# A change to a kernel

A Trainium2 kernel in Tile. Each change is traced through the code before it is run; then its result is given, and at the end why.

## The inputs

From the reference program:

~~~python
D_MODEL = 2048
BATCH = 1
SEQ = 512
DEPTH = 1
GRID_W = 64
CTX_LEN = 256
EPS = 1e-6
NEG_INF = -1e30
CONV_CH = D_MODEL // 4
CONV_K = 31
NA_HEADS = 16
NA_HD = D_MODEL // 32
NA_DIM = NA_HEADS * NA_HD
NA_KH_MAX = 8
NA_KW = 16
NA_QB = 16
NA_KB = 32
HG_HEADS = 4
HG_DK = D_MODEL // 16
HG_DV = HG_DK
HG_DIM = HG_HEADS * HG_DK
HG_CHUNK = 64
MIX_DIM = CONV_CH + NA_DIM + HG_DIM
OFF_NA = 2 * CONV_CH
OFF_HG = OFF_NA + 3 * NA_DIM
IN_DIM = OFF_HG + 5 * HG_DIM
N_GROUPS = 4
EXP_PER_GROUP = 8
N_EXPERTS = N_GROUPS * EXP_PER_GROUP
TOP_K = 2
D_EXPERT = D_MODEL // 4
MOE_BLOCK = 128
kernel_name = "hybrid_conv_natten_hgrn2_hmoe_dit"
_drawn_inputs = setup_inputs
def setup_inputs(seed: int = 0) -> dict:
    key = jax.random.key(seed)
    ks = jax.random.split(key, 26)
    f32 = jnp.float32
    D = D_MODEL
    inv = D ** -0.5
    def nrm(k, shape, s):
        return jax.random.normal(k, shape, f32) * s
    return {
        "x": nrm(ks[0], (BATCH, SEQ, D), 1.0),
        "c": nrm(ks[1], (BATCH, D), 1.0),
        "ctx": nrm(ks[2], (BATCH, CTX_LEN, D), 1.0),
        "c_ctx": nrm(ks[3], (D,), 1.0),
        "w_ada": nrm(ks[4], (DEPTH, D, 6 * D), 0.5 * inv),
        "b_ada": nrm(ks[5], (DEPTH, 6 * D), 0.02),
        "g_mix": 1.0 + nrm(ks[6], (DEPTH, D), 0.02),
        "g_ffn": 1.0 + nrm(ks[7], (DEPTH, D), 0.02),
        "w_in": nrm(ks[8], (DEPTH, D, IN_DIM), inv),
        "conv_w": nrm(ks[9], (DEPTH, CONV_K, CONV_CH), CONV_K ** -0.5),
        "conv_b": nrm(ks[10], (DEPTH, CONV_CH), 0.02),
        "conv_ln_g": 1.0 + nrm(ks[11], (DEPTH, CONV_CH), 0.02),
        "conv_ln_b": nrm(ks[12], (DEPTH, CONV_CH), 0.02),
        "na_rpb": nrm(ks[13], (DEPTH, NA_HEADS, 2 * NA_KH_MAX - 1, 2 * NA_KW - 1), 0.1),
        "hgrn_lb": nrm(ks[14], (DEPTH, 2, HG_DIM), 0.5),
        "hgrn_norm_g": 1.0 + nrm(ks[15], (DEPTH, HG_DIM), 0.02),
        "w_out": nrm(ks[16], (DEPTH, MIX_DIM, D), MIX_DIM ** -0.5),
        "w_router_group": nrm(ks[17], (DEPTH, D, N_GROUPS), inv),
        "b_router_group": nrm(ks[18], (DEPTH, N_GROUPS), 0.01),
        "w_router_expert": nrm(ks[19], (DEPTH, D, N_EXPERTS), inv),
        "b_router_expert": nrm(ks[20], (DEPTH, N_EXPERTS), 0.01),
        "w_exp_gate": nrm(ks[21], (DEPTH, N_EXPERTS, D, D_EXPERT), inv),
        "w_exp_up": nrm(ks[22], (DEPTH, N_EXPERTS, D, D_EXPERT), inv),
        "w_exp_down": nrm(ks[23], (DEPTH, N_EXPERTS, D_EXPERT, D), D_EXPERT ** -0.5),
        "g_final": 1.0 + nrm(ks[24], (D,), 0.02),
    }
def setup_inputs(seed=0):
    import zlib
    import numpy as np
    out = dict(_drawn_inputs(seed))
    spreads = {}
    factors = {'ctx': 2.679,
     'b_ada': 2.992,
     'g_mix': 8.0,
     'g_ffn': 4.912,
     'conv_b': 33.758,
     'conv_ln_g': 24.355,
     'conv_ln_b': 23.146,
     'na_rpb': 8.0,
     'hgrn_norm_g': 8.0,
     'b_router_group': 7.736,
     'b_router_expert': 8.0,
     'g_final': 8.318}
    for name, (base, spread) in spreads.items():
        noise = np.random.default_rng([zlib.crc32(name.encode()), seed]).standard_normal(out[name].shape)
        drawn = base * np.exp(spread * noise) if base else spread * noise
        out[name] = jnp.asarray(drawn.astype(out[name].dtype))
    for name, factor in factors.items():
        out[name] = (out[name] * factor).astype(out[name].dtype)
    return out
~~~

## The kernel

This version passes the check below. Parts that the changes do not touch are left out, as marked.

~~~python
from collections import deque
from contextlib import ExitStack
import concourse.bass as bass
import concourse.tile as tile
from concourse import mybir
from concourse._compat import with_exitstack
F32 = mybir.dt.float32
F32R = mybir.dt.float32r
BF16 = mybir.dt.bfloat16
U8 = mybir.dt.uint8
AF = mybir.ActivationFunctionType
ALU = mybir.AluOpType
AX = mybir.AxisListType
PSUM = bass.MemoryType.PSUM
P = 128
D = 2048
KT = D // P
T = 512
L = 256
S = T + L
ROWS = 8
CK = 31
HC = 4
NHEAD = 16
NE = 32
NL = 4 + NE
CAP = 64
EPS = 1e-6
RUN = 265
AHEAD = 20
NSTART = 6
LEAD = 2
SUMS = (3, 6, 9)
BUDGET, ATTN, MOST = 0.7, 1.0, 3
NW = 6
SPLITS = {0: (4,), 1: (5,), 2: (6, 7), 4: (8,), 5: (9,), 6: (10, 11), 8: (12,), 9: (13,), 10: (14,), 11: (15,)}
STEPS = (0, 3, 3, 2, 2, 1, 1, 1, 1, 1, 1, 0, 0)
FIRST = (6, 4, 4, 2)
BOTH = ("k", "v", "zf", "zb", "i")
HEAD = ("zf", "zb", "i", "hq", "g")
MIX_ORDER = [0, 1, 2, 3, 12, 13, 14, 15, 4, 5, 6, 7, 8, 9, 10, 11]
@with_exitstack
def hybrid_block_kernel(ctx: ExitStack, tc: tile.TileContext, I, out):
# ... lines 44 to 46 left out
    const = ctx.enter_context(tc.tile_pool(name="const", bufs=1))
    psum = ctx.enter_context(tc.tile_pool(name="psum", bufs=4, space=PSUM))
    def mmbank(name):
        return psum.tile([P, 512], F32, name=name, tag="mm")
    def bank(name):
        return psum.tile([P, 512], F32, name=name, tag="bg")
    s_work, s_x = (ctx.enter_context(ExitStack()) for _ in range(2))
    slab = ctx.enter_context(tc.tile_pool(name="slab", bufs=1))
    work = s_work.enter_context(tc.tile_pool(name="work", bufs=1))
    xpool = s_x.enter_context(tc.tile_pool(name="xpool", bufs=1, side="right"))
    vec = work.tile([P, I["vec"].shape[1]], F32, name="vec")
    nc.sync.dma_start(vec, I["vec"])
    cf = const.tile([P, 256], F32, name="cf")
    nc.sync.dma_start(cf, I["cf"])
    onesc = work.tile([P, P], F32, name="onesc")
    nc.gpsimd.memset(onesc, 1.0 / 512)
    ident = cf[:, 0:128]
    ones = cf[:, 128:256]
    c_in = vec[:, 0:32].rearrange("p (k t) -> p k t", t=2)
    b_ada = vec[:, 32:128]
    g_mix = vec[:, 128:144]
    g_ffn = vec[:, 144:160]
# ... lines 69 to 74 left out
    strips = vec[:, 302:306]
    sc = work.tile([P, KT, 2], F32, name="sc")
    nc.scalar.activation(sc, c_in, AF.Silu)
    mods = const.tile([P, 6, KT, 2], F32, name="mods")
    warm = const.tile([P, 1], F32, name="warm")
    def table(f):
        nc.scalar.activation(warm, ones[:, 0:1], f)
    table(AF.Ln)
    def rsqrt_newton(dst, v, r):
        nc.vector.scalar_tensor_tensor(v, v, -0.5, r, op0=ALU.mult, op1=ALU.mult)
        nc.vector.tensor_mul(v, v, r)
        nc.vector.scalar_tensor_tensor(dst, v, 1.5, r, op0=ALU.add, op1=ALU.mult)
    def t2(name, dtype=F32, shape=None):
        return work.tile(shape or [P, 512], dtype, name=name, tag="t2", bufs=27)
    def t1(name, dtype=F32, shape=None):
        return work.tile(shape or [P, 256], dtype, name=name, tag="t1", bufs=7)
    def raw(name, shape=None):
        return slab.tile(shape or [P, 512], F32, name=name, tag="raw", bufs=6)
    def small(name, w=1):
        return work.tile([P, w], F32, name=name, tag=f"s{w}", bufs=8)
    def split_tiles(n):
        return [slab.tile([P, n], F32R, name=name, tag=name, bufs=2) for name in ("wh", "wl")]
    def split(w, n=512, scale=None):
        wh, wl = split_tiles(n)
        if scale:
            nc.scalar.mul(wh, w, scale)
            nc.vector.scalar_tensor_tensor(wl, w, scale, wh.bitcast(F32), op0=ALU.mult, op1=ALU.subtract)
        else:
            nc.scalar.copy(wh, w)
            nc.vector.tensor_sub(wl, w, wh.bitcast(F32))
        return wh, wl
    cs = work.tile([P, KT, 32], F32, name="cs", tag="bias", bufs=2)
# ... lines 107 to 117 left out
    def head_load():
# ... lines 119 to 122 left out
        else:
            if q == 1:
                w = raw("w_ada")
            elif q in (0, 4):
                w = work.tile([P, 512], F32, name="w_ada", tag="kx", bufs=4)
# ... lines 128 to 131 left out
    def head_get(*key):
        while seq and (len(here) < AHEAD or key not in here):
            head_load()
        return here.pop(key)
# ... lines 136 to 145 left out
    xh = xpool.tile([P, KT, S], F32R, name="xh")
    xl = xpool.tile([P, KT, S], F32R, name="xl")
    def head_mm(k, q, acc):
        w = head_get("ada", k, q)
        for i in range(2):
            kt = 2 * q + i
            g = kt % 4
            nc.tensor.matmul(acc[32 * g:32 * g + 32, 0:256], cs[:, kt, :], w[:, 256 * i:256 * i + 256],
                             start=kt < 4, stop=kt >= KT - 4, tile_position=(0, 32 * g))
    def head_mods(k, a_s):
        pm = bank("pm")
        nc.tensor.matmul(pm[:, 0:2], a_s[:, 0:128], sel, start=True, stop=True)
        nc.tensor.matmul(pm[:, 2:4], a_s[:, 128:256], sel, start=True, stop=True)
        t = small("m2", 2)
        nc.vector.tensor_scalar(t, pm[:, 0:2], b_ada[:, 16 + k:17 + k], 1.0, op0=ALU.add, op1=ALU.add)
        nc.vector.tensor_scalar(mods[:, 1, k, :], pm[:, 2:4], b_ada[:, k:k + 1], None, op0=ALU.add)
        nc.vector.tensor_scalar(mods[:, 0, k, :], t, g_mix[:, k:k + 1], None, op0=ALU.mult)
    def modulated(k):
        x_t, a, b = xs[k], mods[:, 0, k, 0:1], mods[:, 1, k, 0:1]
        nc.scalar.activation(xh[:, k, 0:T], x_t, AF.Identity, bias=b, scale=a)
        nc.vector.tensor_scalar(x_t, x_t, a, b, op0=ALU.mult, op1=ALU.add)
        nc.vector.tensor_sub(xl[:, k, 0:T], x_t, xh[:, k, 0:T].bitcast(F32))
    def product(po, h, l, mh_, ml_, first, last):
        nc.tensor.matmul(po, h, mh_, start=first, stop=False)
        nc.tensor.matmul(po, h, ml_, start=False, stop=False)
        nc.tensor.matmul(po, l, mh_, start=False, stop=last)
    ps0 = {}
    wst = {}
    def start_product(k, u):
        if k == 0:
            ps0[u] = (mmbank if u < 4 else bank)(f"p_start{u}")
        wh, wl = wst[k, u // 3]
        sl = slice(128 * (u % 3), 128 * (u % 3) + 128)
        product(ps0[u], wh[:, sl], wl[:, sl], xh[:, k, 0:T], xl[:, k, 0:T], k == 0, k == KT - 1)
    def run(q, n):
        for _ in range(min(n, len(q))):
            q.popleft()()
# ... lines 183 to 188 left out
    def head_rows(k):
        acc = bank("acc")
        for q in range(8):
            head_mm(k, q, acc)
        a_s = t1("a_s")
        nc.scalar.copy(a_s, acc[:, 0:256])
        return a_s
    def head_tile(k):
        nc.vector.tensor_mul(xs[k], xs[k], rstd)
        for half in range(2):
            wst[k, half] = split(head_get("st", k, half)[:, 0:384], 384)
# ... lines 200 to 210 left out
    def context():
        acc = None
        for j, x_t in enumerate(xcs):
            sq = t2("sq", shape=[P, 2, L])
            nc.scalar.activation(sq, x_t, AF.Square)
            if j:
                nc.gpsimd.tensor_tensor(acc, acc, sq, op=ALU.add)
            else:
                acc = sq
            if j % 4 == 3:
                yield 0.1
        yield 0.1
        yield 0.0
        ssc = bank("ssc")
        for j in range(2):
            nc.tensor.matmul(ssc[:, 0:L], ones, acc[:, j], start=j == 0, stop=j == 1)
        v, r = t1("v1"), t1("r1")
        nc.vector.tensor_scalar(v, ssc[:, 0:L], 1.0 / D, EPS, op0=ALU.mult, op1=ALU.add)
        yield 0.3
        nc.scalar.activation(r, v, AF.Ln)
        nc.scalar.activation(r, r, AF.Exp, scale=-0.5)
        yield 0.1
        rsqrt_newton(r, v, r)
        yield 1.0
        rows = r[:, None, :].to_broadcast([P, 2, L])
        for j in range(LEAD + 8):
            if j < 8:
                nc.gpsimd.tensor_tensor(xcs[j], xcs[j], rows, op=ALU.mult)
            j -= LEAD
            if j < 0:
                continue
            for i in range(2):
                k, x_t = 2 * j + i, xcs[j][:, i]
                nc.scalar.activation(x_t, x_t, AF.Identity, bias=mods[:, 1, k, 1:2], scale=mods[:, 0, k, 1:2])
            h, l = (t[:, 2 * j:2 * j + 2, T:S] for t in (xh, xl))
            nc.scalar.copy(h, xcs[j])
            nc.gpsimd.tensor_tensor(l, xcs[j], h.bitcast(F32), op=ALU.subtract)
            yield 0.0
    cmask = work.tile([P, 3, 256], BF16, name="cmask")
    lmask = work.tile([P, 8, P], U8, name="lmask")
    for v in range(3):
        m = t1("cm")
        nc.sync.dma_start(m, I["cmask"][:, v])
        nc.gpsimd.tensor_copy(cmask[:, v], m)
    for v in range(0, 8, 4):
        m = t2("lm", shape=[P, 4, P])
        nc.sync.dma_start(m, I["lmask"][:, v:v + 4])
        nc.gpsimd.tensor_copy(lmask[:, v:v + 4], m)
    mix = {}
    taps = deque()
    stages = deque()
    mod_ops = deque()
    def step(n=1):
        cost, rest = 0.0, []
        for _ in range(n):
            while stages:
                try:
                    y = next(stages[0])
                    cost += y if isinstance(y, float) else 0.2
                    if callable(y):
                        cost += 0.8
                        rest.append(y)
                    break
                except StopIteration:
                    stages.popleft()
        return cost, rest
    def rest_of_mods():
        loads = deque()
        def load(j, kt):
            w = raw("w_ada2")
            nc.sync.dma_start(w, I["w_ada2"][j, :, kt])
            loads.append(w)
        seq = [(j, kt) for j in range(16) for kt in range(KT)]
        ahead = iter(seq)
        accs = {}
        def one(j, kt):
            nxt = next(ahead, None)
            if nxt:
                load(*nxt)
            if kt == 0:
                accs[j] = t2("m_acc")
                nc.vector.tensor_scalar(accs[j], loads.popleft(), sc[:, kt, 0:1], None, op0=ALU.mult)
            else:
                nc.vector.scalar_tensor_tensor(accs[j], loads.popleft(), sc[:, kt, 0:1], accs[j],
                                               op0=ALU.mult, op1=ALU.add)
        def total(j):
            a = accs.pop(j)
            sums = bank("sums")
            for i in range(4):
                nc.tensor.matmul(sums[32 * i:32 * i + 32, 0:128], ones[:, 0:32], a[:, cc(i)], start=True, stop=True,
                                 tile_position=(0, 32 * i))
            rows = t1("rows", shape=[P, 128])
            nc.scalar.copy(rows, sums[:, 0:128])
            yield
            pm = bank("pm")
            nc.tensor.matmul(pm[:, 0:4], rows, strips, start=True, stop=True)
            yield
            which, k0 = j // 4, 4 * (j % 4)
            m = mods[:, 2 + which, k0:k0 + 4, 0]
            nc.vector.tensor_tensor(m, pm[:, 0:4], b_ada[:, 32 + 16 * which + k0:36 + 16 * which + k0], op=ALU.add)
            if which == 2:
                nc.vector.tensor_scalar(m, m, 1.0, None, op0=ALU.add)
                nc.vector.tensor_mul(m, m, g_ffn[:, k0:k0 + 4])
        def first():
            load(*next(ahead))
            load(*next(ahead))
        mod_ops.append(first)
        sums = None
        for j, kt in seq:
            mod_ops.append(lambda j=j, kt=kt: one(j, kt))
            if j and kt in SUMS:
                mod_ops.append(sums)
            if kt == KT - 1:
                sums = lambda g=total(j): next(g, None)
        mod_ops.extend([sums] * 3)
    def conv_in(j, pa_, pg):
        hp = t2("hp")
        nc.scalar.activation(hp, pg, AF.Sigmoid)
        nc.vector.tensor_mul(hp, pa_, hp)
        mix[j] = t2(f"mix{j}")
        def tap(k):
            d = k - CK // 2
            if d == 0:
                nc.vector.tensor_scalar(mix[j], hp, conv_w[:, j, k:k + 1], conv_b[:, j:j + 1], op0=ALU.mult, op1=ALU.add)
                return
            o, i = slice(max(0, -d), T - max(0, d)), slice(max(0, d), T - max(0, -d))
            nc.vector.scalar_tensor_tensor(mix[j][:, o], hp[:, i], conv_w[:, j, k:k + 1], mix[j][:, o],
                                           op0=ALU.mult, op1=ALU.add)
        for k in [CK // 2] + [k for k in range(CK) if k != CK // 2]:
            taps.append(lambda k=k: tap(k))
    def conv_norm(calm):
        tot = t2("ctot")
        for j in range(3):
            nc.gpsimd.tensor_tensor(tot, mix[j + 1], tot if j else mix[0], op=ALU.add)
        yield
        yield
        mu = bank("mu")
        nc.tensor.matmul(mu, onesc, tot, start=True, stop=True)
        yield
        sqs = []
        for j in range(4):
            nc.vector.tensor_tensor(mix[j], mix[j], mu, op=ALU.subtract)
            sqs.append(t2("csq"))
            nc.scalar.activation(sqs[j], mix[j], AF.Square)
# ... lines 355 to 358 left out
        yield
        var = bank("var")
        nc.tensor.matmul(var, onesc, sqs[0], start=True, stop=True)
        yield
        v, r = t2("rs_v"), t2("rs_r")
        nc.vector.tensor_scalar(v, var, 1.0, EPS, op0=ALU.mult, op1=ALU.add)
        nc.scalar.activation(r, v, AF.Ln)
        yield
        nc.scalar.activation(r, r, AF.Exp, scale=-0.5)
# ... lines 368 to 377 left out
    def chunks(t):
        return t.rearrange("p (c t) -> p c t", t=P)
    def cc(c):
        return slice(128 * c, 128 * c + 128)
    def gate_of(pz, pzc):
        f, fc, k, kc = t2("f"), t1("fc"), t2("k"), t1("kc")
        nc.scalar.activation(f, pz, AF.Sigmoid)
        nc.scalar.activation(k, pz, AF.Sigmoid, scale=-1.0)
        nc.scalar.activation(fc, pzc[:, 0:L], AF.Sigmoid)
        nc.scalar.activation(kc, pzc[:, 0:L], AF.Sigmoid, scale=-1.0)
        return f, fc, k, kc
    def context_key(d, fc, kc):
        w = t1("wc")
        a, b = (w[:, L - 2::-1], fc[:, L - 1:0:-1]) if d == 0 else (w[:, 1:L], fc[:, 0:L - 1])
        e = L - 1 if d == 0 else 0
        nc.gpsimd.memset(w[:, e:e + 1], 1.0)
        nc.vector.tensor_tensor_scan(a, b, b, 1.0, op0=ALU.mult, op1=ALU.min)
        nc.vector.tensor_mul(w, w, kc)
        return w
    def gate_in(d, pz, pzc):
        f, fc, k, kc = gate_of(pz, pzc)
        return f, k, context_key(d, fc, kc)
    def copy_in(ps):
        v, vc = t2("iv"), t1("ivc")
        nc.scalar.copy(v, ps[0])
        nc.scalar.copy(vc, ps[1][:, 0:L])
        return v, vc
    def silu_in(pz, name):
        r = t2(name)
        nc.scalar.activation(r, pz, AF.Silu)
        return r
    def hgrn(h, z, vals, q, g):
# ... lines 410 to 414 left out
        A = t2("A")
        X, lv = {}, {}
        def end(d, m):
            return m - 1 if d == 0 else 0
# ... lines 419 to 434 left out
            def rest():
                for d in range(2):
                    n, f, e = near[d], 1 - near[d], end(d, m)
                    nc.vector.tensor_mul(v4(pp[d])[:, :, n], v4(pp[d])[:, :, n],
                                         v4(pp[d])[:, :, f, e:e + 1].to_broadcast(shp))
            return rest
        def products(b, keys, queries, other=0):
            for c in range(4):
                for j in range(2):
                    s_, t_ = 128 * c + 64 * j, 128 * c + 64 * (j ^ other)
                    nc.tensor.matmul(b[64 * j:64 * j + 64, t_:t_ + 64], keys[:, s_:s_ + 64], queries[:, t_:t_ + 64],
                                     start=True, stop=True, tile_position=(0, 64 * j))
        def quarter(t, j, i):
            return t[64 * j:64 * j + 64, :, 64 * i:64 * i + 64]
        def take(b, l):
            for j in range(2):
                if l == 6:
                    nc.scalar.copy(quarter(chunks(A), j, 1 - j), quarter(chunks(b), j, 1 - j))
                    continue
                mk = quarter(lmask, j, j)[:, l:l + 1].to_broadcast([64, 4, 64])
                to, new = quarter(chunks(A), j, j), quarter(chunks(b), j, j)
                if l == 0:
                    nc.vector.tensor_tensor(to, new, mk, op=ALU.mult)
                else:
                    nc.vector.copy_predicated(to, mk, new)
        def level_mm(l):
            b = lv[l] = bank("lv")
            products(b, *X.pop(l), l == 6)
        def level_take(l):
            take(lv.pop(l), l)
# ... lines 465 to 489 left out
        order = ((0, 1, 2, 3), (3, 2, 1, 0))
# ... lines 491 to 509 left out
        S_ = []
        for d in range(2):
            S_.append(work.tile([P, P], F32, name="S0", tag="st", bufs=4))
# ... lines 513 to 515 left out
        for n in range(4):
# ... lines 517 to 524 left out
            if n < 3:
                for d in range(2):
                    c = order[d][n]
                    s1 = work.tile([P, P], F32, name="S1", tag="st", bufs=4)
# ... lines 529 to 552 left out
    def by_unit(t):
        return t.rearrange("p (r u c) -> p u r c", r=ROWS, c=8)
    def units(t):
        return t.rearrange("p (u r c) -> p u r c", r=ROWS, c=8)
    def bias_of(h):
# ... lines 558 to 563 left out
        B = work.tile([P, 4, 256], F32, name="bias", tag="bias", bufs=2)
# ... lines 565 to 569 left out
        return B
    def pair_of(t, first, second, n=256):
        return bass.AP(tensor=t.tensor, offset=t.offset + first, ap=[list(t.ap[0]), [second - first, 2], [1, n]])
    HALF = (slice(0, 64), slice(64, 128))
    def keys_in(ps):
        kx = [work.tile([P, S], F32R, name="kx", tag="kx", bufs=4) for _ in range(2)]
        kl, klc = t2("kl", F32R), t1("klc", F32R)
        for h, hs in enumerate(HALF):
            nc.scalar.copy(units(kx[h][hs, 0:T]), by_unit(ps[0][hs]))
            nc.scalar.copy(kx[h][hs, T:S], ps[1][hs, 0:L])
            nc.vector.tensor_tensor(units(kl[hs]), by_unit(ps[0][hs]), units(kx[h][hs, 0:T].bitcast(F32)), op=ALU.subtract)
            nc.vector.tensor_tensor(klc[hs], ps[1][hs, 0:L], kx[h][hs, T:S].bitcast(F32), op=ALU.subtract)
        for h, hs in enumerate(HALF):
            nc.gpsimd.dma_start(kx[h][HALF[1 - h], 0:T], kl[hs])
            nc.gpsimd.dma_start(kx[h][HALF[1 - h], T:S], klc[hs])
        return kx
    def values_in(ps):
        t, c = t2("vT"), t1("vC")
        nc.scalar.copy(units(t), by_unit(ps[0]))
        nc.scalar.copy(c, ps[1][:, 0:L])
        return t, c
    def queries_in(ps):
        qx = [t2(f"qx{h}", F32R) for h in range(2)]
        ql = t2("ql", F32R)
        for h, hs in enumerate(HALF):
            nc.scalar.copy(units(qx[h][hs]), by_unit(ps[0][hs]))
            nc.gpsimd.dma_start(qx[h][HALF[1 - h]], qx[h][hs])
            nc.vector.tensor_tensor(units(ql[hs]), by_unit(ps[0][hs]), units(qx[h][hs].bitcast(F32)), op=ALU.subtract)
        return qx, ql
    def attention(p, kx, vv, qq):
        vT, vC = vv
        b = [bank(f"vt{i}") for i in range(3)]
        srcs = [vT[:, 64 * u:64 * u + 128] for u in range(7)] + [vC[:, 0:128], vC[:, 128:256]]
        for i, s_ in enumerate(srcs):
            nc.tensor.transpose(b[i // 4][:, cc(i % 4)], s_, ident)
        bias = [bias_of(2 * p + h) for h in range(2)]
        yield
        va_, vb_, vx = t2("va"), t2("vb"), t1("vx", shape=[P, 128])
        nc.vector.tensor_copy(va_, b[0])
        nc.scalar.copy(vb_, b[1])
        nc.vector.tensor_copy(vx, b[2][:, 0:128])
        vtile = [(va_, vb_, vx)[i // 4][:, cc(i % 4)] for i in range(9)]
        while "q" not in qq:
            yield
        yield
        qx, ql = qq["q"]
        o = None
        U0 = (0, 1, 3, 4)
        sS, sums, ptS = {}, {}, {}
        for n in range(7):
            j = n - 3
            if j >= 0:
                if o is None:
                    o = bank("o")
                for t in range(4):
                    vt = vtile[U0[j] + 2 * t] if t < 2 else vtile[5 + t]
                    for h, hs in enumerate(HALF):
                        nc.tensor.matmul(o[hs, cc(j)], vt[:, hs], ptS[j, h][:, cc(t)], start=t == 0, stop=t == 3,
                                         tile_position=(0, 64 * h))
            j = n - 1
            if 0 <= j < 4:
                for h in range(2):
                    rs = small("rs")
                    nc.vector.reciprocal(rs, sums[j, h])
                    nc.scalar.mul(sS[j, h], sS[j, h], rs)
            if n < 4:
                for h, hs in enumerate(HALF):
                    s_ps = bank("sc")
                    u = 64 * U0[n]
                    nc.tensor.matmul(s_ps, qx[h][:, cc(n)], pair_of(kx[h], u, T), start=True, stop=False)
                    nc.tensor.matmul(s_ps, ql[hs, cc(n)], pair_of(kx[h][hs], u, T), start=False, stop=True)
                    s_ = sS[n, h] = t2("s")
                    nm, sm = small("nm"), small("sm")
                    v = (0, 1, 1, 2)[n]
                    nc.vector.tensor_tensor_reduce(s_.rearrange("p (a b) -> p a b", a=2),
                                                   s_ps.rearrange("p (a b) -> p a b", a=2),
                                                   pair_of(bias[h], 256 * v, 768), -1.0, 3.0e38,
                                                   op0=ALU.add, op1=ALU.min, accum_out=nm)
                    nc.scalar.activation(s_, s_, AF.Exp, bias=nm, scale=-1.0, accum_out=sm)
                    sums[n, h] = sm
            j = n - 2
            if 0 <= j < 4:
                for h in range(2):
# ... lines 653 to 656 left out
                    if h:
                        nc.scalar.copy(x, pt)
                    else:
                        nc.vector.tensor_copy(x, pt)
            yield ATTN
        mix[4 + p] = t2(f"mix{4 + p}")
        nc.vector.tensor_copy(by_unit(mix[4 + p]), units(o))
        yield
    order = unit_order()
    jobs = deque()
    got = {}
    count = {"conv": 0, "h": 0, "p": 0}
    def finish(n, ps):
        if n == "a":
            got["a"] = ps[0]
        elif n == "gate":
            conv_in(count["conv"], got["a"], ps[0])
            count["conv"] += 1
        elif n in ("zf", "zb"):
            got[n] = gate_in(int(n == "zb"), *ps)
        elif n == "i":
            got[n] = copy_in(ps)
# ... lines 679 to 688 left out
        if all(m in got for m in HEAD):
# ... lines 690 to 693 left out
    def add_tick(load, mm, scale=None):
        ticks.append((load, mm, scale))
# ... lines 696 to 700 left out
            def load(w, q=q):
                nc.sync.dma_start(w, I["w_in"][u - NSTART, :, 4 * q:4 * q + 4])
# ... lines 703 to 718 left out
    n_in = len(ticks)
    mh, ml, halves = {}, {}, {}
    ob, pl = {}, {}
    TWO = (slice(0, NL), slice(64, 64 + NL))
    waiting = deque()
    def out_tile(dt, po):
        xt = ob["xt"].pop(dt)
# ... lines 726 to 734 left out
        waiting.append((dt, xt))
        while waiting and (dt % 2 or dt == KT - 2):
            k, x_ = waiting.popleft()
            sl = TWO[k % 2]
            nc.tensor.matmul(pl["log"][sl], ob["wrs"][:, k], x_, start=k < 2, stop=k >= KT - 2,
                             tile_position=(0, sl.start))
        if dt == KT - 1:
            rows = pt.rearrange("p (t d) -> p t d", t=4)
            sqs = [ob["pool"].tile([P, P], F32, name="sq", tag="sq", bufs=4) for _ in range(4)]
# ... lines 744 to 754 left out
        for t in range(4):
            sq = ob["pool"].tile([P, P], F32, name="sq", tag="sq", bufs=4)
# ... lines 757 to 761 left out
    for dts in [range(4)] + [range(dt, dt + 1) for dt in range(4, KT - 4)] + [range(KT - 4, KT)]:
        for q in range(4):
            for dt in dts:
                def load(w, dt=dt, q=q):
                    nc.sync.dma_start(w, I["w_out"][dt, :, 4 * q:4 * q + 4])
                def mm(wh, wl, dt=dt, q=q):
                    if q == 0:
                        banks[dt] = mmbank("po")
                    po = banks[dt]
                    for i in range(4):
                        m = MIX_ORDER[4 * q + i]
                        product(po, wh[:, cc(i)], wl[:, cc(i)], mh[m], ml[m], q == 0 and i == 0, q == 3 and i == 3)
                    if q == 3:
                        jobs.append(lambda: stages.append(out_tile(dt, po)))
                add_tick(load, mm)
    loaded, parts = deque(), deque()
    pending = deque()
    def refill(n):
        while len(loaded) < n and pending:
            w = raw("w")
            pending.popleft()(w)
            loaded.append(w)
    def tick(beside):
        refill(3)
        if not parts:
            parts.append(split(loaded.popleft(), scale=ticks[0][2]))
            refill(3)
        load, mm, _ = ticks.popleft()
        if loaded:
            nxt = loaded.popleft()
            later = lambda: parts.append(split(nxt, scale=ticks[0][2]))
        else:
            later = lambda: None
        wh, wl = parts.popleft()
        later()
        n = len(jobs)
        mm(wh, wl)
        beside(n)
    for l, _, _ in ticks:
        pending.append(l)
    refill(3)
    parts.append(split(loaded.popleft()))
    xcs = []
    for k in range(0, KT, 2):
        xcs.append(t2(f"xc{k}", shape=[P, 2, L]))
        nc.sync.dma_start(xcs[-1], I["cT"][:, k:k + 2])
    for u in range(NSTART):
        finish(order[u][0], (ps0[u], None))
    rest_of_mods()
    normed, calm = [None], [False]
    ctx_steps = context()
    def beside_in(i, n):
        run(jobs, n)
        cost, rest = step(1)
        cost += next(ctx_steps, 0.0)
        spare = (3.9 if order[NSTART + i // 4][0] in BOTH else 2.6) - 0.6 - cost
        ops = max(0, int(spare / BUDGET))
        m = min(ops, (2 if i % 2 == 0 else 1) if taps else MOST)
        run(mod_ops, m)
        run(taps, ops - m)
        for f in rest:
            f()
        if not taps and normed[0] is None and count["conv"] == 4 and i > 20:
            normed[0] = conv_norm(lambda: calm[0])
        elif normed[0] and i % 2 == 0:
            calm[0] = order[NSTART + i // 4][0] == "q" and i % 4 == 2
            next(normed[0], None)
    for i in range(n_in):
        tick(lambda n: beside_in(i, n))
    s_x.close()
    xres = ctx.enter_context(tc.tile_pool(name="xres", bufs=1, side="right"))
    xr = xres.tile([P, 4, D], F32, name="xr", tag="x")
    mixs = ctx.enter_context(tc.tile_pool(name="mixs", bufs=1, side="right"))
    ga1, B2, A2, ga2 = (mods[:, i, :, 0] for i in (2, 3, 4, 5))
    def four(which, name, dtype=F32):
        return mixs.tile([P, 4, 512], dtype, name=name, tag=f"m{which}")
    def split_mix(*at):
        for n in at:
            q, m = n // 4, MIX_ORDER[n]
            if n % 4 == 0:
                halves[q] = [four(2 * q + j, "mx", F32R) for j in range(2)]
            mh[m], ml[m] = (t[:, n % 4] for t in halves[q])
            nc.scalar.copy(mh[m], mix[m])
            (nc.gpsimd if 4 <= n < 15 else nc.vector).tensor_tensor(ml[m], mix[m], mh[m].bitcast(F32), op=ALU.subtract)
    def open_out():
        s_work.close()
        kp = ob["keep"] = ctx.enter_context(tc.tile_pool(name="keep", bufs=1))
        iota = ob["iota"] = kp.tile([P, 516], F32, name="iota")
        nc.sync.dma_start(iota, I["iota"])
        ob["ga2b"] = kp.tile([P, D], F32, name="ga2b")
        ob["g_fin"] = kp.tile([P, KT], F32, name="g_fin")
        nc.sync.dma_start(ob["g_fin"], I["g_fin"])
        ob["s_w"] = ctx.enter_context(ExitStack())
        ob["wpool"] = ob["s_w"].enter_context(tc.tile_pool(name="wpool", bufs=NW))
        ob["s_ob"] = ctx.enter_context(ExitStack())
        p = ob["pool"] = ob["s_ob"].enter_context(tc.tile_pool(name="ob", bufs=1))
        ob["tri"] = p.tile([P, 2, P], BF16, name="tri")
        nc.gpsimd.memset(ob["tri"][:, 1], 1.0)
        ob["ssq"] = p.tile([P, 4, KT], F32, name="ssq")
        cl = ob["cl"] = p.tile([P, NL], F32, name="cl")
        ob["xt"] = {}
        wr = p.tile([P, KT, NL], F32, name="wr")
        nc.sync.dma_start(wr, I["w_r"])
        tri = p.tile([P, P], F32, name="tri32")
        nc.sync.dma_start(tri, I["tri"])
        nc.gpsimd.tensor_copy(ob["tri"][:, 0], tri)
        ob["rev"] = p.tile([P, NL], F32, name="rev")
        nc.sync.dma_start(ob["rev"], I["rev"])
        br = p.tile([P, NL], F32, name="br")
        nc.sync.dma_start(br, I["b_r"].to_broadcast([P, NL]))
        wrs = ob["wrs"] = p.tile([P, KT, NL], F32, name="wrs")
        nc.gpsimd.tensor_tensor(wrs, wr, A2[:, :, None].to_broadcast([P, KT, NL]), op=ALU.mult)
        nc.gpsimd.tensor_tensor(wr, wr, B2[:, :, None].to_broadcast([P, KT, NL]), op=ALU.mult)
        def constant():
            ws = p.tile([P, NL], F32, name="ws")
            nc.vector.tensor_reduce(ws, wr.rearrange("p k n -> p n k"), axis=AX.X, op=ALU.add)
            yield
            pcn = bank("pcn")
            nc.tensor.matmul(pcn[:, 0:NL], ones, ws, start=True, stop=True)
            nc.vector.tensor_tensor(cl, pcn[:, 0:NL], br, op=ALU.add)
            yield
        ob["constant"] = constant()
    def load_xt(dt):
        xt = ob["xt"][dt] = ob["pool"].tile([P, T], F32, name="xt", tag="xt", bufs=6)
        nc.sync.dma_start(xt, I["xT"][dt])
    def rows(t, k, n):
        return t[:, 0:2 * k * n // 512].rearrange("p a (b n) -> p (a b) n", n=n).rearrange("p (e k) n -> p e k n", e=2)
    wseq = deque()
    def add(name, e, k, nk, o, n):
        v = I[name][e:e + 2].rearrange("e (k p) n -> p e k n", p=P)
        wseq.append((nk, n, v[:, :, k:k + nk, o:o + n]))
# ... lines 893 to 911 left out
    def load_weights(n=1000):
        while places and wseq and n:
            n -= 1
            at = places.popleft()
            if at not in until or total - len(wseq) < until[at]:
                nk, c, v = wseq.popleft()
                if at == "w":
                    w = ob["wpool"].tile([P, 4, 512], F32, name="w", tag="w")
                elif at == "m":
                    w = moe.tile([P, 4, 512], F32, name="wm", tag="wm")
                else:
                    w = four(at, "w")
                w = rows(w, nk, c)
                for j in range(2):
                    nc.sync.dma_start(w[:, j], v[:, j])
                wtiles.append((w, at))
    def next_w():
        places.extend(used)
        used.clear()
        load_weights()
        w, at = wtiles.popleft()
        used.append(at)
        return w
    def beside_out(i, n):
        run(jobs, n)
        if i < 12:
            step(1)
            run(mod_ops, len(mod_ops))
            if i == 11:
                step(1000)
            split_mix(*SPLITS.get(i, ()))
            if i == 11:
                open_out()
        else:
            if i == 12:
                for dt in range(4):
                    load_xt(dt)
            if i >= 16 and i % 4 == 0:
                load_xt(i // 4)
            if i in (14, 15):
                next(ob["constant"])
            else:
                step(1)
            if i >= 16 and i % 4 == 2 and i < 16 + 4 * NW:
                load_weights(1)
            if i > 48 and i % 4 == 0:
                load_weights(2)
            if i == n_out - 2:
                table(AF.Sqrt)
                logs = ob["pool"].tile([P, T], F32, name="logs", tag="xt", bufs=6)
                adder = ob["pool"].tile([P, NL], F32, name="adder")
                nc.gpsimd.memset(logs, 0.0)
                nc.gpsimd.tensor_tensor(adder, ident[:, TWO[0]], ident[:, TWO[1]], op=ALU.add)
                ob["logs"] = logs, adder
    while taps:
        run(taps, 1)
    split_mix(*range(4))
    n_out = len(ticks)
    for i in range(n_out):
        tick(lambda n: beside_out(i, n))
    run(jobs, len(jobs))
    step(1000)
    keep, rt, iota, ga2b = ob["keep"], ob["pool"], ob["iota"], ob["ga2b"]
    def tiny(name, shape, dtype=F32, pool=None):
        return (pool or rt).tile([P] + shape, dtype, name=name)
    def rsqrt4(sums, new):
        v, r = new("q_v"), new("q_r")
        nc.vector.tensor_scalar(v, sums, 1.0 / D, EPS, op0=ALU.mult, op1=ALU.add)
        nc.scalar.activation(r, v, AF.Sqrt)
        nc.vector.reciprocal(r, r)
        return v, r
    def token_parts(n, engine=nc.vector):
        c, t = n // 4, n % 4
        x_ = xr[:, t, 512 * c:512 * c + 512]
        if ob["parts"]:
            h, l = ob["parts"][:, n % 2], ob["parts"][:, 2 + n % 2]
        elif n % 4 < 2:
            h, l = split_tiles(512)
        else:
            h, l = (slab.tile([P, 512], F32R, name="part", tag="raw", bufs=6) for _ in range(2))
        nc.scalar.copy(h, x_)
        engine.tensor_tensor(l, x_, h.bitcast(F32), op=ALU.subtract)
        return h, l
# ... lines 995 to 998 left out
    rst = keep.tile([P, 4], F32, name="rst")
# ... lines 1000 to 1003 left out
    held = [mmbank("held") for _ in range(4)]
    ga2_ = tiny("ga2", [KT])
    def gate_rows(a, b):
        if a:
            nc.scalar.copy(ga2_[:, a:b], ga2[:, a:b])
        for k in range(a, b):
            nc.tensor.matmul(held[k // 4][:, cc(k % 4)], (ga2_ if a else ga2)[:, k:k + 1].to_broadcast([P, P]), ident,
                             start=True, stop=True)
# ... lines 1012 to 1018 left out
    def bc(ap, n):
        return ap[:, :, None].to_broadcast([P, 4, n])
    def by_group(ap):
        return ap.rearrange("p t (g e) -> p t g e", g=4)
    def over(ap):
        return ap[:, :, :, None].to_broadcast([P, 4, 4, 8])
# ... lines 1025 to 1065 left out
    place = keep.tile([P, 4, NE], F32, name="place")
    nc.vector.scalar_tensor_tensor(place, pp[:, 0:4 * NE].rearrange("p (t e) -> p t e", t=4), 1.0, take,
                                   op0=ALU.add, op1=ALU.mult)
    aux = keep.tile([P, 4, 1 + NE], F32, name="aux")
    def weights():
        gs, den = tiny("gs", [4], pool=keep), tiny("den", [4, 4], pool=keep)
        nc.vector.tensor_reduce(gs, eg, axis=AX.X, op=ALU.add)
        nc.vector.tensor_scalar(den, e2, 1.0, None, op0=ALU.add)
        nc.vector.tensor_tensor(den, den, bc(gs, 4), op=ALU.mult)
        nc.vector.reciprocal(den, den)
        nc.vector.tensor_tensor(den, den, gh, op=ALU.mult)
        nc.vector.tensor_tensor(by_group(oh2), by_group(oh2), over(e2), op=ALU.mult)
        nc.vector.tensor_tensor(oh1, oh1, oh2, op=ALU.add)
        nc.vector.tensor_tensor(by_group(aux[:, :, 1:]), by_group(oh1), over(den), op=ALU.mult)
        nc.vector.tensor_copy(aux[:, :, 0], iota[:, 512:516])
    ob["s_ob"].close()
    s_moe = ctx.enter_context(ExitStack())
    moe = s_moe.enter_context(tc.tile_pool(name="moe", bufs=1))
    places.append("m")
    turn = deque([held[0], held[1]])
    def prod():
        turn.rotate()
        return turn[0]
    def gather(g):
        oh = moe.tile([P, 4, 4, CAP], F32R, name="oh", tag="oh", bufs=1)
# ... lines 1091 to 1094 left out
        hs = []
# ... lines 1096 to 1100 left out
        for n in range(16):
# ... lines 1102 to 1115 left out
            if n == 3:
# ... lines 1117 to 1120 left out
                norm = moe.tile([P, 256], F32, name="norm", tag="norm", bufs=1)
                nc.scalar.copy(norm, pr[:, 0:256])
            if t == 3:
                for i in range(4):
                    k = 4 * c + i
                    h = moe.tile([P, 256], F32, name="hg", tag="hg", bufs=16)
# ... lines 1127 to 1132 left out
    fs = keep.tile([P, 4, 5], F32, name="fs")
    def square(t, i, x):
        nc.scalar.activation(raw("fsq")[:, 0:x.shape[1]], x, AF.Square, accum_out=fs[:, t, i:i + 1])
    def gather_next(g):
        nonlocal coming, slots
        coming = gather(g)
        slots = next(coming)
        steps(STEPS[0])
    def steps(n):
        for _ in range(n):
            next(coming)
    def combine(oht, c, o, n, hl, last=False, ts=range(4)):
        x = xf.get(c)
        if x is None:
# ... lines 1147 to 1156 left out
    def expert_pair(e, oh, hs):
# ... lines 1158 to 1161 left out
        for name in ("w1", "w3"):
# ... lines 1163 to 1179 left out
            if name == "w1":
# ... lines 1181 to 1188 left out
                tw = moe.tile([P, 2], F32, name="tw", tag="tw", bufs=2)
# ... lines 1190 to 1194 left out
                oht = slab.tile([P, T], F32R, name="oht", tag="raw", bufs=6)
# ... lines 1196 to 1202 left out
        at = slab.tile([P, 512], F32, name="at", tag="raw", bufs=6)
        nc.scalar.copy(at, pt)
        def down(c, o, n):
            pd = prod()
            w, nk = None, 0
            for f in range(4):
                if w is None or f - f0 == w.shape[2]:
                    w, f0 = next_w(), f
                for j in range(2):
                    nc.tensor.matmul(pd[64 * j:64 * j + 64, 0:n], at[:, 128 * f + 64 * j:128 * f + 64 * j + 64],
                                     w[:, j, f - f0], start=f == 0, stop=f == 3, tile_position=(0, 64 * j))
            return pd[:, 0:n]
        def scaled(pd, c, o, n):
            ys = raw("ys")[:, 0:n]
            nc.vector.scalar_tensor_tensor(ys, pd, tw[:, 1:2], ga2b[:, 512 * c + o:512 * c + o + n], op0=ALU.mult, op1=ALU.mult)
            return ys
# ... lines 1219 to 1228 left out
        before = lambda ts: None
# ... lines 1230 to 1243 left out
    def gain(a, b):
        for k in range(4 * a, 4 * b):
            nc.tensor.matmul(gf[k // 4][:, cc(k % 4)], ob["g_fin"][:, k:k + 1].to_broadcast([P, P]), ident, start=True, stop=True)
    coming = gather(0)
    slots = next(coming)
    any_i = keep.tile([1, 1], mybir.dt.int32, name="any_i")
    def overflow():
        far = raw("far", [P, 4, NE])
        nc.vector.tensor_scalar(far, place, float(CAP), None, op0=ALU.is_gt)
        any_p = keep.tile([P, 1], F32, name="any_p")
        nc.vector.tensor_reduce(any_p, far.rearrange("p t e -> p (t e)"), axis=AX.X, op=ALU.max)
        yield
        pn = bank("pn")
        nc.tensor.transpose(pn[0:1, 0:P], any_p, ident)
        any_f = keep.tile([1, 1], F32, name="any_f")
        nc.vector.tensor_reduce(any_f, pn[0:1, 0:P], axis=AX.X, op=ALU.max)
        nc.vector.tensor_copy(any_i, any_f)
        yield
    def gate():
        for q in (2, 3):
            nc.scalar.copy(ga2b[:, 512 * q:512 * q + 512], held[q])
# ... lines 1265 to 1273 left out
    fin = keep.tile([P, 4, 4], F32, name="fin")
    def final():
        nc.vector.tensor_reduce(fin[:, 0], fs, axis=AX.X, op=ALU.add)
        rsqrt_newton(fin[:, 3], *rsqrt4(fin[:, 0], lambda n: fin[:, 1 if n == "q_v" else 2]))
# ... lines 1278 to 1282 left out
    ov = s_ov.enter_context(tc.tile_pool(name="ov", bufs=1))
    def big(shape, name):
        return ov.tile([P] + shape, F32, name=name, tag="big", bufs=2)
    with tc.If(flag > 0):
        far = ov.tile([P, 4, NE], F32, name="far")
        nc.vector.tensor_scalar(far, place, float(CAP), None, op0=ALU.is_gt)
        nc.vector.tensor_tensor(far, far, aux[:, :, 1:], op=ALU.mult)
        hT = ov.tile([P, KT, T], F32, name="hT")
# ... lines 1291 to 1297 left out
        ce = ov.tile([P, 1], F32, name="ce")
        nc.vector.memset(ce, 0.0)
        with tc.For_i(0, NE, 1) as e:
            here_ = ov.tile([P, NE], F32, name="here")
            nc.vector.tensor_scalar(here_, iota[:, 0:NE], ce, None, op0=ALU.is_equal)
            nc.vector.tensor_scalar(ce, ce, 1.0, None, op0=ALU.add)
            pick = ov.tile([P, 4, NE], F32, name="pick")
            nc.vector.tensor_tensor(pick, far, here_[:, None, :].to_broadcast([P, 4, NE]), op=ALU.mult)
            we = ov.tile([P, 4], F32, name="we")
# ... lines 1307 to 1346 left out
    last = ctx.enter_context(tc.tile_pool(name="last", bufs=4))
    for t in range(4):
        o_ = last.tile([P, D], F32, name="o", tag="o")
# ... lines 1350 to 1355 left out
def constants():
# ... lines 1357 to 1381 left out
    rev = np.tile(np.concatenate([np.arange(4, 0, -1), np.tile(np.arange(8, 0, -1), 4)]), (P, 1)).astype(np.float32)
# ... lines 1383 to 1386 left out
    def tiles(v):
        return np.ascontiguousarray(v.reshape(-1, P).T)
    r["xT"] = np.ascontiguousarray(i["x"][0].T.reshape(KT, P, T))
    r["cT"] = np.ascontiguousarray(i["ctx"][0].T.reshape(KT, P, L).transpose(1, 0, 2))
    strips = np.zeros((P, 6), np.float32)
# ... lines 1392 to 1403 left out
    order = unit_order()
# ... lines 1405 to 1413 left out
def unit_order():
    conv = [u for j in range(4) for u in (("a", j), ("gate", 4 + j))]
    head = [[("zf", 40 + h), ("zb", 44 + h), ("i", 36 + h), ("hq", 32 + h), ("g", 48 + h)] for h in range(HC)]
    o = conv[:6] + head[0][3:4] + conv[6:] + head[0][4:] + head[0][:3]
    for h in range(1, HC):
        o += head[h]
    for p in range(8):
        o += [("k", 16 + p), ("v", 24 + p), ("q", 8 + p)]
    return o
_INS = ["x", "c", "ctx", "c_ctx", "w_ada", "b_ada", "g_mix", "g_ffn", "w_in", "conv_w", "conv_b", "conv_ln_g",
        "conv_ln_b", "na_rpb", "hgrn_lb", "hgrn_norm_g", "w_out", "w_router_group", "b_router_group",
        "w_router_expert", "b_router_expert", "w_exp_gate", "w_exp_up", "w_exp_down", "g_final"]
_OUTS = [((1, T, D), "float32")]
def kernel(**inputs):
# ... lines 1428 to 1435 left out
    aps = {n: nc.dram_tensor(n, a.shape, _mybir.dt.from_np(a.dtype), kind="ExternalInput").ap()
           for n, a in arrays.items()}
    shape, dtype = _OUTS[0]
    o = nc.dram_tensor("out_0_dram", shape, _mybir.dt.from_np(_np.dtype(dtype)), kind="ExternalOutput").ap()
# ... lines 1440 to 1444 left out
~~~

## The check

Each version is built for the chip and then run in the instruction-level simulator with its race detector on. The run must end, and the outputs must be finite and agree with the reference within bounds. A version can fail by a data race, a semaphore race, a deadlock, NaN or inf, wrong values, a read of memory that it has not written, or a refusal by the build. The simulator fills memory that was never written with NaN and refuses most reads of bytes that still belong to an earlier tile. Tile gives a tile its slot at its first write; tiles of one tag take their slots in the order in which the code first writes them, while other ready work may be reordered; a deadlock over slots is found when the kernel is built.

## Change 1, to the kernel above

~~~diff
--- before.py
+++ after.py
@@ -31,7 +31,9 @@
 NSTART = 6
 LEAD = 2
 SUMS = (3, 6, 9)
-BUDGET, ATTN, MOST = 0.7, 1.0, 3
+TICK, TICK2, SPLIT, OP, MOST = 2.75, 4.15, 0.85, 0.95, 3
+STEP, LEVEL, ATTN = 0.3, 3.0, -0.7
+JOB = {"gate": 0.7, "zf": 1.4, "zb": 1.4, "k": 2.2, "q": 1.4}
 NW = 6
 SPLITS = {0: (4,), 1: (5,), 2: (6, 7), 4: (8,), 5: (9,), 6: (10, 11), 8: (12,), 9: (13,), 10: (14,), 11: (15,)}
 STEPS = (0, 3, 3, 2, 2, 1, 1, 1, 1, 1, 1, 0, 0)
@@ -256,19 +258,22 @@
         m = t2("lm", shape=[P, 4, P])
         nc.sync.dma_start(m, I["lmask"][:, v:v + 4])
         nc.gpsimd.tensor_copy(lmask[:, v:v + 4], m)
+    lastc = const.tile([P, KT + KT + 4], F32, name="lastc")
+    nc.gpsimd.tensor_copy(lastc[:, 0:KT], sc[:, :, 0])
+    nc.gpsimd.tensor_copy(lastc[:, KT:2 * KT], b_ada[:, 80:96])
+    nc.gpsimd.tensor_copy(lastc[:, 2 * KT:], strips)
     mix = {}
     taps = deque()
     stages = deque()
-    mod_ops = deque()
+    mod_ops, late_ops = deque(), deque()
     def step(n=1):
         cost, rest = 0.0, []
         for _ in range(n):
             while stages:
                 try:
                     y = next(stages[0])
-                    cost += y if isinstance(y, float) else 0.2
+                    cost += y if isinstance(y, float) else LEVEL if callable(y) else STEP
                     if callable(y):
-                        cost += 0.8
                         rest.append(y)
                     break
                 except StopIteration:
@@ -287,11 +292,12 @@
             nxt = next(ahead, None)
             if nxt:
                 load(*nxt)
+            s = sc[:, kt, 0:1] if j < 12 else lastc[:, kt:kt + 1]
             if kt == 0:
-                accs[j] = t2("m_acc")
-                nc.vector.tensor_scalar(accs[j], loads.popleft(), sc[:, kt, 0:1], None, op0=ALU.mult)
+                accs[j] = t2("m_acc") if j < 12 else ob["pool"].tile([P, 512], F32, name="m_acc", tag="m_acc", bufs=2)
+                nc.vector.tensor_scalar(accs[j], loads.popleft(), s, None, op0=ALU.mult)
             else:
-                nc.vector.scalar_tensor_tensor(accs[j], loads.popleft(), sc[:, kt, 0:1], accs[j],
+                nc.vector.scalar_tensor_tensor(accs[j], loads.popleft(), s, accs[j],
                                                op0=ALU.mult, op1=ALU.add)
         def total(j):
             a = accs.pop(j)
@@ -299,15 +305,16 @@
             for i in range(4):
                 nc.tensor.matmul(sums[32 * i:32 * i + 32, 0:128], ones[:, 0:32], a[:, cc(i)], start=True, stop=True,
                                  tile_position=(0, 32 * i))
-            rows = t1("rows", shape=[P, 128])
+            rows = t1("rows", shape=[P, 128]) if j < 12 else ob["pool"].tile([P, 128], F32, name="rows", tag="rows")
             nc.scalar.copy(rows, sums[:, 0:128])
             yield
             pm = bank("pm")
-            nc.tensor.matmul(pm[:, 0:4], rows, strips, start=True, stop=True)
+            nc.tensor.matmul(pm[:, 0:4], rows, strips if j < 12 else lastc[:, 2 * KT:], start=True, stop=True)
             yield
             which, k0 = j // 4, 4 * (j % 4)
             m = mods[:, 2 + which, k0:k0 + 4, 0]
-            nc.vector.tensor_tensor(m, pm[:, 0:4], b_ada[:, 32 + 16 * which + k0:36 + 16 * which + k0], op=ALU.add)
+            b = b_ada[:, 32 + 16 * which + k0:36 + 16 * which + k0] if j < 12 else lastc[:, KT + k0:KT + k0 + 4]
+            nc.vector.tensor_tensor(m, pm[:, 0:4], b, op=ALU.add)
             if which == 2:
                 nc.vector.tensor_scalar(m, m, 1.0, None, op0=ALU.add)
                 nc.vector.tensor_mul(m, m, g_ffn[:, k0:k0 + 4])
@@ -317,12 +324,14 @@
         mod_ops.append(first)
         sums = None
         for j, kt in seq:
-            mod_ops.append(lambda j=j, kt=kt: one(j, kt))
-            if j and kt in SUMS:
-                mod_ops.append(sums)
+            ops = mod_ops if j < 12 else late_ops
+            ops.append(lambda j=j, kt=kt: one(j, kt))
+            if j % 12 and kt in SUMS:
+                ops.append(sums)
             if kt == KT - 1:
                 sums = lambda g=total(j): next(g, None)
-        mod_ops.extend([sums] * 3)
+                if j in (11, 15):
+                    ops.extend([sums] * 3)
     def conv_in(j, pa_, pg):
         hp = t2("hp")
         nc.scalar.activation(hp, pg, AF.Sigmoid)
@@ -633,11 +642,13 @@
                     nc.vector.reciprocal(rs, sums[j, h])
                     nc.scalar.mul(sS[j, h], sS[j, h], rs)
             if n < 4:
+                u = 64 * U0[n]
+                scs = [bank("sc") for _ in HALF]
+                for h in range(2):
+                    nc.tensor.matmul(scs[h], qx[h][:, cc(n)], pair_of(kx[h], u, T), start=True, stop=False)
                 for h, hs in enumerate(HALF):
-                    s_ps = bank("sc")
-                    u = 64 * U0[n]
-                    nc.tensor.matmul(s_ps, qx[h][:, cc(n)], pair_of(kx[h], u, T), start=True, stop=False)
-                    nc.tensor.matmul(s_ps, ql[hs, cc(n)], pair_of(kx[h][hs], u, T), start=False, stop=True)
+                    nc.tensor.matmul(scs[h], ql[hs, cc(n)], pair_of(kx[h][hs], u, T), start=False, stop=True)
+                for h, s_ps in enumerate(scs):
                     s_ = sS[n, h] = t2("s")
                     nm, sm = small("nm"), small("sm")
                     v = (0, 1, 1, 2)[n]
@@ -810,15 +821,24 @@
     rest_of_mods()
     normed, calm = [None], [False]
     ctx_steps = context()
+    room = [0.0]
     def beside_in(i, n):
         run(jobs, n)
         cost, rest = step(1)
         cost += next(ctx_steps, 0.0)
-        spare = (3.9 if order[NSTART + i // 4][0] in BOTH else 2.6) - 0.6 - cost
-        ops = max(0, int(spare / BUDGET))
-        m = min(ops, (2 if i % 2 == 0 else 1) if taps else MOST)
+        if n:
+            cost += JOB.get(order[NSTART + (i - 1) // 4][0], 0.0)
+        room[0] = min(room[0], 0.0) + (TICK2 if order[NSTART + i // 4][0] in BOTH else TICK) - SPLIT - cost
+        ops = max(0, int(room[0] / OP + 0.5))
+        if i >= n_in - 8:
+            ops = max(ops, -(-len(mod_ops) // (n_in - i)))
+        if taps:
+            m = ops // 2
+            run(taps, ops - m)
+        else:
+            m = ops = min(ops, MOST)
         run(mod_ops, m)
-        run(taps, ops - m)
+        room[0] -= OP * ops
         for f in rest:
             f()
         if not taps and normed[0] is None and count["conv"] == 4 and i > 20:
@@ -948,6 +968,7 @@
                     load_xt(dt)
             if i >= 16 and i % 4 == 0:
                 load_xt(i // 4)
+            run(late_ops, 1 if i % 3 == 0 else 2)
             if i in (14, 15):
                 next(ob["constant"])
             else:
~~~

### Trace

1. Hunks in order.
   - Constants: `BUDGET` becomes `TICK, TICK2, SPLIT, OP`, plus `STEP, LEVEL, JOB`; `ATTN` is -0.7.
   - `lastc`: a const tile [128, 36] f32, filled by three GpSimd copies.
   - `step`: costs only.
   - `one`/`total`: for j >= 12 the scalars, accumulator, `rows`, strips and bias come from `lastc` and `ob["pool"]` (new tags `m_acc` x2, `rows` x1).
   - The op queue splits into `mod_ops` (j < 12) and `late_ops`.
   - Attention: two `sc` banks (tag `bg`) are opened together.
   - `beside_in`: new pacing of taps and mod ops.
   - `beside_out`: runs `late_ops` from i = 12.

2. `lastc` operands. `sc[:, :, 0]` is [128, 16], as is `lastc[:, 0:KT]`. The old bias index 32+16*3+k0 is 80+k0, and `b_ada[:, 80:96]` holds exactly that. `strips` is `vec[:, 302:306]`, four columns into 32:36. Everything is SBUF f32, legal for GpSimd. `sc` and `vec` are written before these copies. All 36 columns are written, which closes an unwritten-read question.

3. Do the late ops touch a closed tile? `open_out` runs `s_work.close()` at i = 11, and late ops start at i = 12, after `ob["pool"]` exists. For j >= 12 the late ops touch `lastc`, `ones` (in `cf`, const), `loads` (slab), `mods` (const), PSUM banks and tiles of `ob["pool"]`. `g_ffn` is read only under `which == 2`, so j = 8..11. No late read of `vec` or `sc` remains.

4. Generators. For j = 11, kt = 15, `sums` is `total(11)` and three copies go to `mod_ops`. j = 12 has `j % 12 == 0`, so nothing stale is appended. j = 13, 14, 15 each append the previous total three times, and j = 15 adds its own three. Each total needs three `next` calls: bank `sums` plus copy, `pm`, then the add into `mods`. Every column gets its third call.

5. Are all late ops run? They count 64 + 9 + 3 = 76. Trips 12..63 give 18 trips of one and 34 of two, 86 in all. The first trip i = 12 runs one, i = 13 two, i = 14 two; 45 trips give 75 and the 76th falls at i = 57. `ga2`, that is `mods[:, 5]`, is read by `gate_rows` after the loop, so its writes precede it in code.

6. Raw slots. `one` loads two ahead, so at the end of `mod_ops` the tiles (12,0) and (12,1) stay unread until i = 12 of the output phase. Six slots less two leaves four; `refill(3)` keeps three weights. Later, three weights plus three `w_ada2` is six, as in the input phase. Would a strict rotation jam on the held pair? Slots are taken from a free pool, and the t2 tag already mixes lasting `mix` tiles with short ones, so no rotation is implied.

7. Leftover `mod_ops`: after taps, `ops = min(ops, MOST)` caps even the catch-up rule at three. Any remainder meets `run(mod_ops, len(mod_ops))` at output trip 0, before `open_out` reads `A2` and `B2`. Closed.

8. Attention matmuls. `scs[0]` and `scs[1]` are separate banks, so each `start=True` clears only its own; the Trainium skill's PSUM page limits that clearing to the written bank and quadrants. The `ql` products follow in the two row halves, each into its own bank, with `start=False`. Bank demand: `o` is one, `sc` two, leaving a fourth for `pt` or `sums`. The readers of `sc` need neither `o` nor another bank to finish, so the pair drains. The lines filling `pt` are left out.

9. Output-phase banks: `sums` is copied at once; `pm` is read one late op later. Neither reader needs a later `bg` tile. `pl["log"]` lasts, and `out_tile` is partly left out; the readers of the new tiles still release them.

10. Does slower pacing leave `conv_norm` unfinished? No printed line drains `normed` after the input loop. There are 46*4 = 184 trips. Trip 0 (single unit): 2.75-0.85-0.1 = 1.8, `int(1.8/0.95+0.5)` = 2 ops, one tap. A trip under a BOTH unit has 3.3, so 3 ops and two taps. Taps total 124. Through i = 27 roughly 38 run. Over the next 60 trips levels cost 3.0 with carried debt; about 16 taps per head gives near 88 at i = 88. The last head's stages slow the next 20, and attention's negative cost then speeds things up, so taps end near i = 120.

11. `conv_norm` then has about 30 even trips, and `calm` is true once per `q` unit (the last five at i = 134, 146, 158, 170, 182). The printed yields need about seven calls; some of its lines are left out. The margin looks adequate. In a middle trip the longer-held `hp` tiles are freed by taps that, after the first tap of each j, which takes the slot of `mix[j]`, need only `hp` and an already held `mix[j]`, so those later taps form no slot cycle by themselves. At i = 183 any leftover taps are caught by `while taps`.

12. Does the output phase fit? Additions to `ob` are 2*2048 + 512 = 4608 bytes, plus about 160 in const. Printed tiles: slab 20480, const about 1984, `keep` about 11776, `wpool` 49152, right side 32768 + 65536, `ob` 21024 before the additions. That is 202720, and 207328 with them, against about 212992. Some 5.6 KB remains for `tiny` tiles, several of which are in omitted lines. The total cannot be completed. In the input phase only `lastc` grows, 144 bytes.

13. Names: `BUDGET` has no other printed use. `STEP` and `STEPS`, `SPLIT` and `SPLITS` are distinct. `JOB.get` with i = 0 would index `order[5]`, which is valid. `late_ops` and `ob` are bound before the closures run.

14. Weighing: no certain fault was met. The leading risks are room for the routing tiles beside `m_acc`, then a slot cycle from the new pacing, then an unfinished `conv_norm`. The riskiest new access is the late read of scalars after `s_work` closes, closed by the copies into `lastc` in the const pool. The forecast is a pass, with a refusal for space as the main alternative.

Verdict before the run: it passes the check (chance of passing: 69 in 100).

### Result

The version deadlocked.

~~~text
DeadlockException: Deadlock detected!
Tile w_6698 (needed by I-6699, InstDMACopy from kernel.py::713) is waiting for a slot of tag 'raw' of pool 'slab' (bufs=6); all of that tag's slots are held by w_6565, w_6629, w_ada2_6619, w_ada2_6624, w_ada2_6692, w_ada2_6695.
Tile sc_6663 (needed by I-6665, InstMatmult from kernel.py::648) is waiting for a slot of tag 'bg' of pool 'psum' (bufs=4); all of that tag's slots are held by mu_6627, o_6647, pm_6622, sc_6662.
If the tiles on a line above must be live at the same time, raise bufs= for their tag or give some of them another tag.
  line 1461, in kernel: with _tile.TileContext(nc) as tc:
~~~

## Trying a fix

The second line of the message gives the root: `sc_6663` needs a fifth `bg` bank while `mu_6627`, `o_6647`, `pm_6622` and `sc_6662` hold four. `pm` and `mu` are each written before a `yield` and read only at a later call, so both can span an attention step. The change's `scs = [bank("sc") for _ in HALF]` then asks for two banks beside `o`. The `ql` products and reductions that drain `sc_6662` come after the blocked matmul, and the `pm` and `mu` reads later still. The `raw` line fits as a consequence: `w_ada2` reads queue behind those reductions. A repair can keep `pm` from outliving a call and have `mu` first read in the call that writes it. `var` has the same form, and three `vt` banks also cross a `yield`, so all three short banks are changed here; undoing the pair would leave that.

~~~diff
--- before.py
+++ after.py
@@ -311,5 +311,4 @@
             pm = bank("pm")
             nc.tensor.matmul(pm[:, 0:4], rows, strips if j < 12 else lastc[:, 2 * KT:], start=True, stop=True)
-            yield
             which, k0 = j // 4, 4 * (j % 4)
             m = mods[:, 2 + which, k0:k0 + 4, 0]
@@ -354,7 +353,7 @@
         yield
         yield
+        yield
         mu = bank("mu")
         nc.tensor.matmul(mu, onesc, tot, start=True, stop=True)
-        yield
         sqs = []
         for j in range(4):
@@ -367,7 +366,7 @@
         yield
         yield
+        yield
         var = bank("var")
         nc.tensor.matmul(var, onesc, sqs[0], start=True, stop=True)
-        yield
         v, r = t2("rs_v"), t2("rs_r")
         nc.vector.tensor_scalar(v, var, 1.0, EPS, op0=ALU.mult, op1=ALU.add)
~~~

With `pm` and `var` read in the call that writes them, attention needs `o` and two `sc`, three banks, which leaves one for `mu`, and the waiting `vt` trio leaves one for a short bank. The third call of `total` becomes harmless through `next(g, None)`. `tot` and `sqs[0]` stay in `t2` one call longer. The remaining risks are a `t2` jam from that and a `raw` cycle of its own; a pass is still likelier. Chance of passing: 68 in 100.

The patched version passed the check.

The run confirms that the patch, which drops the `yield` between the matmul and the first read of `pm`, `mu` and `var`, removes the jam; the patched version was not run on a chip. The patch cures the fault and keeps the paired `sc` banks. It gives up the work that stood between each matmul and its read. No run tested a hunk alone, so the `var` hunk is not proven necessary. That `w_ada2` reads queue behind the reductions is an inference.

## Why change 1 failed

A tile keeps its slot until its last reader has run, so a reader that can run only after work that waits for a slot of the same tag cannot free the slot for that wait. Before the change each `sc` bank got both its products and its reduce before the next was opened. One free bank was then enough for attention to go on and for the later readers to be reached.

On a chip. The build stops while the instructions are being ordered, so no program exists and nothing reaches a chip.

The trace in hindsight. Step 8 is where the trace failed. It counted "`o` is one, `sc` two, leaving a fourth for `pt` or `sums`" and concluded "the pair drains". It left out `mu` and `pm`, and it assumed that the first `sc` could be read before the second got a bank. In the printed loop both `start=True` matmuls precede either `ql` matmul.

Step 9 checked banks only for the output phase and said `pm` is "read one late op later". With `SUMS = (3, 6, 9)`, three `one` operations lie between for every total except those of j = 11 and j = 15, which are called three times in a row. In the input phase, needing no later `bg` tile does not make the reader of `pm` safe, because it can follow the stalled reduce in the code order of the vector engine.

Steps 10 and 11 placed `conv_norm` among the attention trips but never asked which bank it held across its `yield`. The patched version has no `yield` between the matmul and the first read of `mu` or of `var`.

To carry over. When a change opens two PSUM tiles of a shared tag before either is finished, count with them every bank of that tag that is still held, also by another interleaved generator across a `yield`, and check whether its reader can run only after the new wait, through its operands or through the order of its engine.
